# A change to a kernel

A Trainium2 kernel in raw Bass. Each change is traced through the code before it is run; then its result is given, and at the end why.

## The inputs

From the reference program:

~~~python
D_MODEL = 2048
BATCH = 1
SEQ = 256
DEPTH = 1
MEM_LEN = 256
A_HEAD_DIM = 128
A_HEADS = D_MODEL // 256
A_KV_HEADS = A_HEADS // 4
A_GROUP = A_HEADS // A_KV_HEADS
WINDOW = 128
BLOCK = 128
N_BUCKETS = 32
MAX_DISTANCE = 128
B_HEADS = D_MODEL // 512
B_KEY_DIM = 64
B_VAL_DIM = 128
GATE_RANK = 16
GATE_TAU = 16.0
GLA_CHUNK = 16
C_WIDTH = D_MODEL // 4
C_BLOCKS = 4
C_BLOCK_DIM = C_WIDTH // C_BLOCKS
CONV_WIDTH = 4
CONV_LEFT = 2
LRU_C = 8.0
X_HEADS = 4
X_HEAD_DIM = D_MODEL // X_HEADS
D_FF = 4 * D_MODEL
EPS = 1e-6
NEG_INF = -1e30
A_Q = A_HEADS * A_HEAD_DIM
A_KV = A_KV_HEADS * A_HEAD_DIM
B_QK = B_HEADS * B_KEY_DIM
B_V = B_HEADS * B_VAL_DIM
SPLIT_SIZES = (A_Q, A_KV, A_KV, B_QK, B_QK, B_V, B_V, GATE_RANK, GATE_RANK, C_WIDTH, C_WIDTH)
D_IN = sum(SPLIT_SIZES)
D_MIX = A_Q + B_V + C_WIDTH
kernel_name = 'hymba_style_parallel_hybrid_encoder'
~~~

The reference program's inputs, by name, type and shape:

~~~text
x: float32 [1, 256, 2048]
mem: float32 [1, 256, 2048]
rel_bias: float32 [32, 8]
w_in: float32 [1, 2048, 4128]
w_out: float32 [1, 2048, 2048]
attn_sink: float32 [1, 8]
gla_w2_f: float32 [1, 16, 256]
gla_b2_f: float32 [1, 256]
gla_w2_b: float32 [1, 16, 256]
gla_b2_b: float32 [1, 256]
gla_norm: float32 [1, 512]
conv_w: float32 [1, 4, 512]
conv_b: float32 [1, 512]
lru_wa: float32 [1, 2, 4, 128, 128]
lru_ba: float32 [1, 2, 512]
lru_wx: float32 [1, 2, 4, 128, 128]
lru_bx: float32 [1, 2, 512]
lru_lambda: float32 [1, 2, 512]
xq: float32 [1, 2048, 2048]
xk: float32 [1, 2048, 2048]
xv: float32 [1, 2048, 2048]
xo: float32 [1, 2048, 2048]
w_up: float32 [1, 2048, 8192]
w_down: float32 [1, 8192, 2048]
norm_mix_pre: float32 [1, 2048]
norm_mix_post: float32 [1, 2048]
norm_mem: float32 [1, 2048]
norm_x_pre: float32 [1, 2048]
norm_x_post: float32 [1, 2048]
norm_ff_pre: float32 [1, 2048]
norm_ff_post: float32 [1, 2048]
~~~

## The kernel

This version passes the check below. Parts that the changes do not touch are left out, as marked.

~~~python
import math
from contextlib import ExitStack
import numpy as np
import concourse.bass as bass
from concourse import mybir
F32 = mybir.dt.float32
F32R = mybir.dt.float32r
U8 = mybir.dt.uint8
ALU = mybir.AluOpType
ACT = mybir.ActivationFunctionType
AX_X = mybir.AxisListType.X
P = 128
SEQ = 256
MEM = 256
D = 2048
D_IN = 4128
D_FF = 8192
TT = SEQ // P
KC = D // P
NB = 512
UPB = KC // 2
RING = 4
SETS = 4
EPS = 1e-6
A_HEADS, A_KV, A_DIM, WINDOW, N_BUCKETS = 8, 2, 128, 128, 32
B_HEADS, B_KEY, B_VAL, RANK, TAU = 4, 64, 128, 16, 16.0
C_BLKS, TAPS, CONV_LEFT, LRU_C = 4, 4, 2, 8.0
# ... lines 28 to 37 stand in the diff
                  ("gla_b2_f", 2), ("gla_b2_b", 2)):
    ROWS[_name] = (_at, _n)
    _at += _n
# ... lines 41 to 43 left out
def block_chunk(u):
    v = u - UPB * BLK_XO
    if 0 <= v < 2 * UPB:
        early = UPB - 2
        if v < 2 * early:
            return BLK_XO + v // early, v % early
# ... lines 50 to 55 stand in the diff
    ident = np.eye(P, dtype=np.float32)
    rel = np.arange(REL) - (SEQ - 1)
    n = np.abs(rel)
# ... lines 59 to 67 left out
def build_program(nc, t, out):
    ctx = ExitStack()
    with ctx:
        def sb(name, shape, dt=F32):
            return ctx.enter_context(nc.sbuf_tensor(name, shape, dt))
        def sem(name):
            return ctx.enter_context(nc.semaphore(name))
        XAh, XAl = sb("XAh", [P, KC, SEQ], F32R), sb("XAl", [P, KC, SEQ], F32R)
        XBh, XBl = sb("XBh", [P, KC, SEQ], F32R), sb("XBl", [P, KC, SEQ], F32R)
        raw = sb("raw", [P, RING, 2, NB])
        whi, wlo = sb("whi", [P, SETS, 2, NB], F32R), sb("wlo", [P, SETS, 2, NB], F32R)
        stage = sb("stage", [P, 2, TT, NB])
        KTr = sb("KTr", [P, KC * MEM])
        Vr = sb("Vr", [P, TT * D])
        M = sb("M", [P, 11264])
        Abuf = sb("Abuf", [P, 2048])
        ident = sb("ident", [P, P])
# ... lines 85 to 87 left out
        sm = sb("sm", [P, 64])
# ... lines 89 to 98 left out
        x_in = view(KTr, 0, TT, D)
        gate_w = view(KTr, 0, 2, 2 * C_BLKS, P)
        bias = view(KTr, 0, A_HEADS, SEQ + P)
        KT = view(KTr, 0, KC, MEM)
# ... lines 103 to 105 left out
        Vt = view(Vr, 0, TT, D)
# ... lines 107 to 121 left out
        X, Y, gain = view(M, 0, TT, D), view(M, 4096, TT, D), view(M, 8192, D)
# ... lines 123 to 126 left out
        ssq0, sd0, rs0 = sm[:, 0:4], sm[:, 4:8], sm[:, 8:12]
        ssp = sm[:, 12:20].rearrange("p (t n) -> p t n", t=TT)
        vp, sp_, rp = sm[:, 20:22], sm[:, 22:24], sm[:, 24:26]
# ... lines 130 to 134 left out
        def col(name, i):
            return prm[:, ROWS[name][0] + i:ROWS[name][0] + i + 1]
        gp = ctx.enter_context(nc.psum_tensor("gp", [P, 2, TT, NB], F32))
        tp = ctx.enter_context(nc.psum_tensor("tp", [P, 4, NB], F32))
        tpair = tp[:, :, :].rearrange("p (a b) (c n) -> p a (b c) n", a=2, c=2)
        toep = nc.dram_tensor("toep", [P * A_HEADS * REL], F32, kind="Internal").ap()
        raw_landed = [sem(f"raw_landed{i}") for i in range(RING)]
# ... lines 142 to 154 stand in the diff
        wz_hi, wz_lo, z_mm, z_ready, zT_mm, zT_ready = (sem(n) for n in ("wz_hi", "wz_lo", "z_mm", "z_ready", "zT_mm", "zT_ready"))
        ssq_done, var_done, sd_done, rs_done = sem("ssq_done"), sem("var_done"), sem("sd_done"), sem("rs_done")
        blk_T, blk_copied = sem("blk_T"), sem("blk_copied")
        blk_half = sem("blk_half")
        lam_u, lam_e, lam_done = sem("lam_u"), sem("lam_e"), sem("lam_done")
# ... lines 160 to 164 left out
        b_decay, b_prod, b_zero, b_mm, b_AT = (sem(n) for n in ("b_decay", "b_prod", "b_zero", "b_mm", "b_AT"))
        b_sums, b_cross = sem("b_sums"), sem("b_cross")
        b_o, b_sq, b_var, b_sd, b_norm, b_silu, b_T, ob_hi, ob_lo = (sem(n) for n in ("b_o", "b_sq", "b_var", "b_sd", "b_norm", "b_silu", "b_T", "ob_hi", "ob_lo"))
        n_var, n_sd, n_x, n_T, n_hi, n_lo, n_ssq, n_var2, n_sd2 = (sem(n) for n in ("n_var", "n_sd", "n_x", "n_T", "n_hi", "n_lo", "n_ssq", "n_var2", "n_sd2"))
        q_T, q_copied, q_copied2, x_scores, x_max, x_exp, x_prob, x_T, x_PT, x_pv, x_hi, x_lo = (sem(n) for n in (
# ... lines 170 to 175 stand in the diff
            def load_unit(w, row, column, u):
                sp.dma_start(raw[:, u % RING], w[bass.ds(row, 2 * P), bass.ds(column, NB)]
                             .rearrange("(k p) n -> p k n", p=P)).then_inc(raw_landed[u % RING], 16)
            def load_block(w, b, row, column):
                for c in range(UPB):
                    if not (isinstance(b, int) and UPB * b + c < RING):
                        sp.wait_ge(lo_ready, UPB * b + c - RING + 1)
# ... lines 183 to 201 stand in the diff
                load_unit(t["xo"], 2 * P * c, (b - BLK_XO) * NB, u)
            with sp.Fori(2, D // NB) as n:
                load_block(t["xo"], BLK_XO + n, 0, n * NB)
            with sp.Fori(0, QUARTERS) as q:
                for n in range(4):
# ... lines 207 to 217 stand in the diff
                pool.dma_start(Abuf[at:at + n, 0:P], t[name].rearrange("(r c) -> r c", c=P)).then_inc(rows_landed, 16)
            pool.dma_start(wz_raw, t["w_in"][:, COL_Z:COL_Z + 32].rearrange("(k p) n -> p k n", p=P)).then_inc(wz_landed, 16)
            pool.dma_start(onehot, t["onehot"]).then_inc(rel_landed, 16)
# ... lines 221 to 252 left out
            pool.dma_start(X, t["x"].rearrange("(t p) d -> p t d", p=P)).then_inc(x_again, 16)
            pool.dma_start(gain, t["norm_mix_post"].partition_broadcast(P)).then_inc(gain_landed, 16)
            pool.wait_ge(blk_evac, BLK_OUT + 4)
# ... lines 256 to 268 stand in the diff
                    kc = 2 * c + kk
                    for tok in range(TT):
                        xh, xl = Xh[:, kc, tok * P:(tok + 1) * P], Xl[:, kc, tok * P:(tok + 1) * P]
                        o = gp[:, par, tok, :]
                        pe.matmul(o, xh, whi[:, st, kk, :], start=(kc == 0), stop=False)
                        pe.matmul(o, xh, wlo[:, st, kk, :], start=False, stop=False)
                        mm = pe.matmul(o, xl, whi[:, st, kk, :], start=False, stop=(kc == KC - 1))
                mm.then_inc(unit_done, 1)
            def transpose_block(src, pair, done, chunks=4):
                for i in range(chunks):
# ... lines 279 to 295 stand in the diff
                for tok in range(TT):
                    for kc in range(KC):
                        wh, wl = (w[:, :, :].rearrange("p a b -> p (a b)")[:, kc * 32:(kc + 1) * 32] for w in (XBh, XBl))
                        xh, xl = XAh[:, kc, tok * P:(tok + 1) * P], XAl[:, kc, tok * P:(tok + 1) * P]
                        pe.matmul(tp[:, tok, 0:32], xh, wh, start=(kc == 0), stop=False)
                        pe.matmul(tp[:, tok, 0:32], xh, wl, start=False, stop=False)
                        mm = pe.matmul(tp[:, tok, 0:32], xl, wh, start=False, stop=(kc == KC - 1))
# ... lines 303 to 373 left out
            def cross_scores(n):
# ... lines 375 to 378 left out
                for tok in range(TT):
                    for f in range(4):
                        mm = pe.matmul(tp[:, 2, tok * MEM:(tok + 1) * MEM], qx[:, f, tok * P:(tok + 1) * P], KT[:, 4 * n + f, :],
                                       start=(f == 0), stop=(f == 3))
                mm.then_inc(x_scores, 1)
            def cross_transpose(n):
                pe.wait_ge(x_prob, 2 * (n + 1))
                for mt in range(2):
                    for tok in range(TT):
                        mm = pe.transpose(tp[:, 3, mt * SEQ + tok * P:mt * SEQ + (tok + 1) * P], Px[:, tok, mt * P:(mt + 1) * P], ident[:, :])
                mm.then_inc(x_T, 1)
            def cross_pv(n):
                pe.wait_ge(x_PT, n + 1)
                for f in range(4):
                    for mt in range(2):
# ... lines 394 to 408 stand in the diff
                    pe.wait_ge(xT_lo, 2 * c + 2)
                elif u == UPB * BLK_K:
                    pe.wait_ge(mT_lo, KC)
                elif u == U_OUT:
                    pe.wait_ge(oa_lo, 2)
                    pe.wait_ge(ob_lo, 4)
# ... lines 415 to 432 stand in the diff
                    z_product()
                if u == 8:
                    pe.wait_ge(rel_landed, 32)
                    pe.matmul(tp[0:A_HEADS, 2, 0:REL], rel_tab[:, :], onehot, start=True, stop=True).then_inc(rel_mm, 1)
# ... lines 437 to 498 left out
                for n in range(X_HEADS):
                    u0 = U_Q + UPB * n
                    if u == u0 + 9:
# ... lines 502 to 505 left out
                        transpose_block(stage[:, n % 2], 0, q_T)
                    if u == u0 + 10:
                        cross_scores(n)
                    if u == u0 + 13:
# ... lines 510 to 525 stand in the diff
                        pe.wait_ge(h_sq, 4 * q + m + 1)
# ... lines 527 to 532 stand in the diff
                act.wait_ge(raw_landed[slot % RING], landed)
                if not (isinstance(u, int) and u < SETS):
                    act.wait_ge(unit_done, u - SETS + 1)
                nc.scalar.copy(whi[:, slot % SETS], raw[:, slot % RING]).then_inc(hi_ready, 1)
            def chunk_hi(pair, Xh, kc0, gname, done):
# ... lines 538 to 552 stand in the diff
                    act.wait_ge(n_ssq, 2 * k + tok)
                nc.scalar.activation(stage[:, :, :, :].rearrange("p a b n -> p (a b n)"), X[:, tok, :], ACT.Square,
                                     accum_out=ssn[:, tok:tok + 1]).then_inc(n_ssq, 1)
            def next_root(k):
                act.wait_ge(n_var2, k + 1)
                nc.scalar.activation(vn, vn, ACT.Sqrt).then_inc(n_sd2, 1)
            def block_square(b, n, k):
                act.wait_ge(unit_done, block_end(b))
# ... lines 561 to 584 stand in the diff
                    nc.scalar.activation(stage[:, :, :, :].rearrange("p a b n -> p (a b n)"), src, ACT.Square,
                                         accum_out=ssq0[:, i:i + 1]).then_inc(ssq_done, 1)
                if u == 9:
                    act.wait_ge(var_done, 1)
                    nc.scalar.activation(sd0, sd0, ACT.Sqrt).then_inc(sd_done, 1)
# ... lines 590 to 690 left out
                for j in range(6):
                    if u == 8 * j + 14:
                        act.wait_ge(blk_T, j + 1)
                        dst = (cx, cy, kT, qT[:, 0:4], qT[:, 4:8], bqk)[j]
                        nc.scalar.copy(dst[:, 0:2, :], tpair[:, 0, 0:2, :]).then_inc(blk_half, 1)
                for j, at in enumerate((88, 91, 94, 102)):
                    if u == at:
                        act.wait_ge(blk_T, 7 + j)
                        nc.scalar.copy(KT[:, 4 * j:4 * j + 2, :], tpair[:, 1, 0:2, :]).then_inc(blk_half, 1)
                for n in range(4):
                    if u == U_OUT + UPB * n + 11:
# ... lines 702 to 714 stand in the diff
                    u0 = U_Q + UPB * n
                    if u == u0 + 13:
                        act.wait_ge(q_T, n + 1)
                        nc.scalar.copy(qx[:, 0:2, :], tpair[:, 0, 0:2, :]).then_inc(q_copied, 1)
                    if u == u0 + 15:
                        act.wait_ge(x_max, n + 1)
                        for tok in range(TT):
                            nc.scalar.activation(Px[:, tok, :], tp[:, 2, tok * MEM:(tok + 1) * MEM], ACT.Exp,
                                                 bias=nm[:, tok:tok + 1], accum_out=den[:, tok:tok + 1]).then_inc(x_exp, 1)
# ... lines 724 to 740 stand in the diff
                            act.wait_ge(blk_evac, BLK_MLP + 8 * q + n + 1)
# ... lines 742 to 753 stand in the diff
                                         accum_out=ssp[:, tok, n:n + 1]).then_inc(y_sq, 1)
            with act.Fori(0, QUARTERS - 1) as q:
                quarter(q, False)
            quarter(QUARTERS - 1, True)
# ... lines 758 to 763 stand in the diff
            def own(ins):
                steps[0] += 1
                ins.then_inc(dve_step, 1)
                dve.wait_ge(dve_step, steps[0])
            def lo(u, slot):
                dve.wait_ge(hi_ready, u + 1)
                nc.vector.tensor_tensor(wlo[:, slot % SETS], raw[:, slot % RING], whi[:, slot % SETS].bitcast(F32), ALU.subtract) \
                    .then_inc(lo_ready, 1)
            def chunk_lo(pair, Xh, Xl, kc0, gname, hi_sem, hi_base, done):
                for i in range(4):
                    if i % 2 == 0:
                        dve.wait_ge(hi_sem, hi_base + i + 2)
                    nc.vector.scalar_tensor_tensor(out=Xl[:, kc0 + i, :], in0=tpair[:, pair, i, :], scalar=col(gname, kc0 + i),
                                                   in1=Xh[:, kc0 + i, :].bitcast(F32), op0=ALU.mult, op1=ALU.subtract).then_inc(done, 1)
            def evac(b, dst, scale, lo_col=0, hi_col=NB, done=True):
                dve.wait_ge(unit_done, block_end(b))
                for tok in range(TT):
                    ins = nc.vector.tensor_scalar(dst[:, tok, :], gp[:, b % 2, tok, lo_col:hi_col], scale[:, tok:tok + 1], None, ALU.mult)
                if done:
                    ins.then_inc(blk_evac, 1)
            def gain_block(b, n, k):
# ... lines 785 to 816 stand in the diff
            def next_rsqrt(k):
                dve.wait_ge(n_sd2, k + 1)
                own(nc.vector.reciprocal(rn, vn))
                if k == 0:
# ... lines 821 to 833 stand in the diff
                if u == 8:
                    dve.wait_ge(prm_T, 2)
                    nc.vector.tensor_copy(prm[:, KC:N_ROWS], tp[:, 0, KC:N_ROWS]).then_inc(prm_ready, 1)
                    dve.wait_ge(prm_ready, 2)
# ... lines 838 to 844 stand in the diff
                    dve.wait_ge(sd_done, 1)
                    own(nc.vector.reciprocal(rs0, sd0))
                    own(nc.vector.tensor_scalar(rbq, rs0[:, 0:2], B_KEY ** -0.5, None, ALU.mult))
# ... lines 848 to 1033 left out
                if u == 99:
                    for i in range(4):
                        if i % 2 == 0:
                            dve.wait_ge(ob_hi, i + 2)
                        nc.vector.scalar_tensor_tensor(out=XAl[:, 8 + i, :], in0=tpair[:, 0, i, :], scalar=col("gla_norm", i),
                                                       in1=XAh[:, 8 + i, :].bitcast(F32), op0=ALU.mult, op1=ALU.subtract).then_inc(ob_lo, 1)
                for j, at in enumerate((88, 91, 94, 102)):
                    if u == UPB * (BLK_K + j) + 11:
                        dve.wait_ge(blk_T, 5 + j)
                        evac(BLK_K + j, stage[:, j % 2], rs0[:, 2:4])
# ... lines 1044 to 1062 stand in the diff
                for n in range(X_HEADS):
                    u0 = U_Q + UPB * n
                    if u == u0 + 11:
# ... lines 1066 to 1081 left out
                    if u == u0 + 18:
                        dve.wait_ge(x_T, n + 1)
                        nc.vector.tensor_copy(PTx, tp[:, 3, :].rearrange("p (m n) -> p m n", m=2)).then_inc(x_PT, 1)
                    if u == u0 + 20:
# ... lines 1086 to 1103 stand in the diff
                        if c == UPB * n + 11:
                            dve.wait_ge(unit_done, UPB * (b + n + 1))
                            for tok in range(TT):
                                ins = nc.vector.tensor_scalar(stage[:, n % 2, tok, :], gp[:, n % 2, tok, :], rn[:, tok:tok + 1], 0.0, ALU.mult, ALU.max)
# ... lines 1108 to 1114 stand in the diff
                            add_down(b + 4 + n, n)
                        if last and c == 4 * UPB + UPB * n + 13:
                            final_gain(n)
            def add_down(b, n):
                dve.wait_ge(unit_done, UPB * (b + 1))
                for tok in range(TT):
                    ins = nc.vector.tensor_tensor(Y[:, tok, NB * n:NB * (n + 1)], gp[:, n % 2, tok, :], Y[:, tok, NB * n:NB * (n + 1)], ALU.add)
                ins.then_inc(blk_evac, 1)
                dve.wait_ge(blk_evac, b + 1)
            def final_gain(n):
                dve.wait_ge(gain_landed, 48)
                for tok in range(TT):
                    dst = Y[:, tok, NB * n:NB * (n + 1)] if n < 3 else stage[:, 1, tok, :]
                    if n < 3:
                        dve.wait_ge(y_sq, 2 * n + tok + 1)
                    ins = nc.vector.tensor_tensor(dst, Y[:, tok, NB * n:NB * (n + 1)], gain[:, NB * n:NB * (n + 1)], ALU.mult)
                own(ins)
# ... lines 1132 to 1146 stand in the diff
def kernel(**inputs):
    import concourse.bacc as bacc
    from concourse.bass_utils import run_bass_kernel_spmd
# ... lines 1150 to 1165 left out
~~~

## The check

Each version is built for the chip and then run in the instruction-level simulator with its race detector on. The run must end, and the outputs must be finite and agree with the reference within bounds. A version can fail by a data race, a semaphore race, a deadlock, NaN or inf, wrong values, a read of memory that it has not written, or a refusal by the build. The simulator fills memory that was never written with NaN and refuses most reads of bytes that still belong to an earlier tile.

## Change 1, to the kernel above

~~~diff
--- before.py
+++ after.py
@@ -28,10 +28,12 @@
 X_HEADS, X_DIM = 4, 512
 COL_AQ, COL_AK, COL_BQ, COL_BV, COL_BG, COL_Z, COL_CX, COL_CY = 0, 1024, 1536, 2048, 2560, 3072, 3104, 3616
 IN_BLOCKS = [COL_CX, COL_CY, COL_AK, COL_AQ, COL_AQ + NB, COL_BQ, COL_BV, COL_BG]
-BLK_K, BLK_V, BLK_OUT, BLK_Q, BLK_XO, BLK_MLP = 8, 12, 16, 20, 24, 28
+BLK_K, BLK_V, BLK_OUT, BLK_V_LAST, BLK_Q, BLK_XO, BLK_MLP = 8, 12, 15, 19, 20, 24, 28
 QUARTERS = 4
 U_OUT, U_Q, U_XO, U_MLP = UPB * BLK_OUT, UPB * BLK_Q, UPB * BLK_XO, UPB * BLK_MLP
 UPQ = 8 * UPB
+HALF = NB // 2
+LEAD = UPB
 ROWS, _at = {}, 0
 for _name, _n in (("norm_mix_pre", 16), ("norm_mem", 16), ("norm_x_pre", 16), ("norm_ff_pre", 16), ("gla_norm", 4),
                   ("conv_w", 16), ("conv_b", 4), ("lru_ba", 8), ("lru_bx", 8), ("lru_lambda", 8),
@@ -50,6 +52,8 @@
         v -= 2 * early
         return BLK_XO + v // 2, early + v % 2
     return u // UPB, u % UPB
+def v_block(n):
+    return BLK_V + n if n < X_HEADS - 1 else BLK_V_LAST
 def block_end(b):
     return UPB * (b + 1) - (2 if isinstance(b, int) and b == BLK_XO else 0)
 def constants():
@@ -142,13 +146,16 @@
         hi_ready, lo_ready, unit_done = sem("hi_ready"), sem("lo_ready"), sem("unit_done")
         blk_evac = sem("blk_evac")
         sq_read = sem("sq_read")
-        x_landed = [sem(f"x_landed{j}") for j in range(4)]
+        x_landed = [sem(f"x_landed{j}") for j in range(UPB)]
         mem_landed, ident_landed, rows_landed, wz_landed = (sem(n) for n in ("mem_landed", "ident_landed", "rows_landed", "wz_landed"))
         row0_landed = sem("row0_landed")
         rel_landed, masks_landed, sink_landed, w2_landed = (sem(n) for n in ("rel_landed", "masks_landed", "sink_landed", "w2_landed"))
         gatew_landed, toep_written, bias_landed = sem("gatew_landed"), sem("toep_written"), sem("bias_landed")
         x_again, gain_landed, out_stored = sem("x_again"), sem("gain_landed"), sem("out_stored")
         tab_set = sem("tab_set")
+        tok1_gained = sem("tok1_gained")
+        y_added, rp_final, y_scaled, y_sum = (sem(n) for n in ("y_added", "rp_final", "y_scaled", "y_sum"))
+        pe_warm = sem("pe_warm")
         prm_T, prm_ready, rel_mm, rel_ready = sem("prm_T"), sem("prm_ready"), sem("rel_mm"), sem("rel_ready")
         xT, xT_hi, xT_lo = sem("xT"), sem("xT_hi"), sem("xT_lo")
         mT, mT_hi, mT_lo = sem("mT"), sem("mT_hi"), sem("mT_lo")
@@ -170,6 +177,12 @@
             "q_T", "q_copied", "q_copied2", "x_scores", "x_max", "x_exp", "x_prob", "x_T", "x_PT", "x_pv", "x_hi", "x_lo"))
         y_zero, h_sq, h_T, h_hi, h_lo, y_sq, y_out = (sem(n) for n in ("y_zero", "h_sq", "h_T", "h_hi", "h_lo", "y_sq", "y_out"))
         dve_step = sem("dve_step")
+        DVE_TILES, POOL_TILES = ((0, 0), (1, 0), (2, 0), (3, 0), (3, 1)), ((0, 1), (1, 1), (2, 1))
+        out_d = out.rearrange("(t p) d -> p t d", p=P)
+        def store(engine, j, tok):
+            engine.dma_start(out_d[:, tok, NB * j:NB * (j + 1)], Y[:, tok, NB * j:NB * (j + 1)]).then_inc(out_stored, 16)
+        def half_bank(h):
+            return tpair[:, h // 2 % 2, 2 * (h % 2):2 * (h % 2) + 2, :]
         block = ctx.enter_context(nc.Block())
         @block.sync
         def _(sp):
@@ -183,19 +196,26 @@
                     load_unit(w, row + 2 * P * c, column, c)
             w_in = t["w_in"]
             x_d = t["x"].rearrange("(t p) d -> p t d", p=P)
-            sp.dma_start(ident[:, :], t["ident"]).then_inc(ident_landed, 16)
-            for j in range(4):
-                sp.dma_start(x_in[:, :, NB * j:NB * (j + 1)], x_d[:, :, NB * j:NB * (j + 1)]).then_inc(x_landed[j], 16)
-                load_unit(w_in, 2 * P * j, IN_BLOCKS[0], j)
+            def load_x(h):
+                sp.dma_start(x_in[:, :, HALF * h:HALF * (h + 1)], x_d[:, :, HALF * h:HALF * (h + 1)]).then_inc(x_landed[h], 16)
+            for u, halves in enumerate(((0,), (1,), (2, 3), (4, 5))):
+                for h in halves:
+                    load_x(h)
+                load_unit(w_in, 2 * P * u, IN_BLOCKS[0], u)
+            for h in (6, 7):
+                load_x(h)
             sp.dma_start(mem_in, t["mem"].rearrange("(t p) d -> p t d", p=P)).then_inc(mem_landed, 16)
             for c in range(RING, UPB):
                 sp.wait_ge(lo_ready, c - RING + 1)
                 load_unit(w_in, 2 * P * c, IN_BLOCKS[0], c)
             for b in range(1, 8):
                 load_block(w_in, b, 0, IN_BLOCKS[b])
-            for b0, w in ((BLK_K, t["xk"]), (BLK_V, t["xv"]), (BLK_OUT, t["w_out"]), (BLK_Q, t["xq"])):
-                with sp.Fori(0, D // NB) as n:
+            for b0, w, blocks in ((BLK_K, t["xk"], 4), (BLK_V, t["xv"], 3), (BLK_OUT, t["w_out"], 4)):
+                with sp.Fori(0, blocks) as n:
                     load_block(w, b0 + n, 0, n * NB)
+            load_block(t["xv"], BLK_V_LAST, 0, 3 * NB)
+            with sp.Fori(0, D // NB) as n:
+                load_block(t["xq"], BLK_Q + n, 0, n * NB)
             for u in range(U_XO, U_XO + 2 * UPB):
                 b, c = block_chunk(u)
                 sp.wait_ge(lo_ready, u - RING + 1)
@@ -207,11 +227,10 @@
                     load_block(t["w_up"], BLK_MLP + 8 * q + n, 0, q * D + n * NB)
                 for n in range(4):
                     load_block(t["w_down"], BLK_MLP + 8 * q + 4 + n, q * D, n * NB)
-            out_d = out.rearrange("(t p) d -> p t d", p=P)
-            for j in range(4):
-                sp.wait_ge(y_out, 2 * (j + 1))
-                sp.dma_start(out_d[:, :, NB * j:NB * (j + 1)], Y[:, :, NB * j:NB * (j + 1)]).then_inc(out_stored, 16)
-            sp.wait_ge(out_stored, 4 * 16)
+            for i, (j, tok) in enumerate(DVE_TILES):
+                sp.wait_ge(y_out, i + 1)
+                store(sp, j, tok)
+            sp.wait_ge(out_stored, (len(DVE_TILES) + len(POOL_TILES)) * 16)
         @block.gpsimd
         def _(pool):
             for name, (at, n) in list(ROWS.items())[1:]:
@@ -256,13 +275,20 @@
             pool.dma_start(gain, t["norm_x_post"].partition_broadcast(P)).then_inc(gain_landed, 16)
             pool.wait_ge(blk_evac, BLK_XO + 4)
             pool.dma_start(gain, t["norm_ff_post"].partition_broadcast(P)).then_inc(gain_landed, 16)
-            pool.wait_ge(n_x, 16)
+            pool.wait_ge(n_x, 32)
             pool.memset(Y, 0.0).then_inc(y_zero, 1)
+            for i, (j, tok) in enumerate(POOL_TILES):
+                pool.wait_ge(y_scaled, i + 1)
+                v = Y[:, tok, NB * j:NB * (j + 1)]
+                nc.gpsimd.tensor_tensor(v, v, X[:, tok, NB * j:NB * (j + 1)], ALU.add).then_inc(y_sum, 1)
         @block.tensor
         def _(pe):
             def unit(b, u, c, par, Xh, Xl):
                 if c == 0 and not (isinstance(b, int) and b < 2):
                     pe.wait_ge(blk_evac, b - 1)
+                for k, b0 in enumerate((BLK_OUT, BLK_XO)):
+                    if c == 0 and isinstance(b, int) and b0 + 2 <= b < b0 + 6:
+                        pe.wait_ge(sq_read, 8 * k + 2 * (b - b0 - 1))
                 pe.wait_ge(lo_ready, u + 1)
                 st = (u if isinstance(u, int) else c) % SETS
                 for kk in range(2):
@@ -279,17 +305,23 @@
                     for tok in range(TT):
                         mm = pe.transpose(tpair[:, pair, i, tok * P:(tok + 1) * P], src[:, tok, i * P:(i + 1) * P], ident[:, :])
                 mm.then_inc(done, 1)
-            def x_chunk(j):
-                pe.wait_ge(x_landed[j], 16)
-                if j >= 2:
-                    pe.wait_ge(xT_lo, 4 * (j - 1))
-                transpose_block(x_in[:, :, NB * j:NB * (j + 1)], j % 2, xT)
+            def transpose_half(src, h, tok, done):
+                for i in range(2):
+                    at = HALF * h + i * P
+                    mm = pe.transpose(half_bank(h)[:, i, tok * P:(tok + 1) * P], src[:, tok, at:at + P], ident[:, :])
+                if done is not None:
+                    mm.then_inc(done, 1)
+            def x_half(h):
+                pe.wait_ge(x_landed[h], 16)
+                if h >= 4:
+                    pe.wait_ge(xT_lo, 2 * (h - 3))
+                for tok in range(TT):
+                    transpose_half(x_in, h, tok, xT if tok == TT - 1 else None)
             pe.wait_ge(ident_landed, 16)
             pe.wait_ge(row0_landed, 16)
             pe.transpose(tp[:, 3, 0:KC], rows[0:KC, :], ident[0:KC, 0:KC]).then_inc(prm_T, 1)
-            x_chunk(0)
-            pe.wait_ge(prm_ready, 1)
-            x_chunk(1)
+            x_half(0)
+            x_half(1)
             def z_product():
                 pe.wait_ge(wz_lo, 1)
                 pe.wait_ge(prm_ready, 2)
@@ -394,15 +426,12 @@
                         mm = pe.matmul(tpair[:, 1, f, :], Vt[:, mt, n * X_DIM + f * P:n * X_DIM + (f + 1) * P], PTx[:, mt, :],
                                        start=(mt == 0), stop=(mt == 1))
                 mm.then_inc(x_pv, 1)
-            def next_chunk(k, j):
-                if j >= 2:
-                    pe.wait_ge(n_lo, KC * k + 4 * (j - 1))
+            def next_half(k, h):
+                if h >= 4:
+                    pe.wait_ge(n_lo, KC * k + 2 * (h - 3))
                 for tok in range(TT):
-                    pe.wait_ge(n_x, 8 * k + 2 * j + tok + 1)
-                    for i in range(4):
-                        mm = pe.transpose(tpair[:, j % 2, i, tok * P:(tok + 1) * P],
-                                          X[:, tok, NB * j + i * P:NB * j + (i + 1) * P], ident[:, :])
-                mm.then_inc(n_T, 1)
+                    pe.wait_ge(n_x, 16 * k + 2 * h + tok + 1)
+                    transpose_half(X, h, tok, n_T if tok == TT - 1 else None)
             for u in range(U_MLP):
                 b, c = block_chunk(u)
                 if b == 0:
@@ -415,18 +444,15 @@
                     pe.wait_ge(oc_lo, 1)
                 elif b in (BLK_XO, BLK_XO + 1) and c % 2 == 0:
                     pe.wait_ge(x_lo, 2 * (c // 2 + 1))
-                if u == U_Q:
-                    next_chunk(0, 0)
-                    next_chunk(0, 1)
                 if b == BLK_Q:
                     pe.wait_ge(n_lo, 2 * c + 2)
-                Xh, Xl = (XBh, XBl) if BLK_K <= b < BLK_OUT or BLK_Q <= b < BLK_XO else (XAh, XAl)
+                Xh, Xl = (XBh, XBl) if BLK_K <= b < BLK_OUT or b == BLK_V_LAST or b >= BLK_XO else (XAh, XAl)
                 unit(b, u, c, b % 2, Xh, Xl)
-                if u in (U_Q, U_Q + 1):
-                    next_chunk(0, 2 + u - U_Q)
-                if u in (0, 1):
-                    x_chunk(2 + u)
-                if u == 4:
+                if U_Q - 6 <= u < U_Q + 2:
+                    next_half(0, u - (U_Q - 6))
+                if u < 6:
+                    x_half(2 + u)
+                if u == 6:
                     pe.wait_ge(rows_landed, 16 * (len(ROWS) - 1))
                     pe.transpose(tp[:, 0, 0:N_ROWS], rows, ident[0:N_ROWS, 0:N_ROWS]).then_inc(prm_T, 1)
                 if u == 7:
@@ -510,16 +536,19 @@
                         cross_transpose(n)
                     if u == u0 + 15:
                         cross_pv(n)
-            for j in range(4):
-                next_chunk(1, j)
-            with pe.Fori(0, QUARTERS) as q:
-                for c0 in range(UPQ):
+            for i in range(16):
+                mm = pe.transpose(tp[:, 3, 0:P], ident[:, :], ident[:, :])
+            mm.then_inc(pe_warm, 1)
+            next_half(1, 0)
+            next_half(1, 1)
+            def quarter(q, first, last):
+                for c0 in range(first, last):
                     n, c = c0 // UPB, c0 % UPB
-                    if n == 0:
+                    if n in (0, 8):
                         pe.wait_ge(n_lo, KC + 2 * c + 2)
                     if n == 4 and c % 2 == 0:
                         pe.wait_ge(h_lo, 4 * q + c // 2 + 1)
-                    Xh, Xl = (XBh, XBl) if n < 4 else (XAh, XAl)
+                    Xh, Xl = (XBh, XBl) if 4 <= n < 8 else (XAh, XAl)
                     unit(BLK_MLP + 8 * q + n, U_MLP + UPQ * q + c0, c, n % 2, Xh, Xl)
                     if c == 1 and 1 <= n <= 4:
                         m = n - 1
@@ -527,6 +556,14 @@
                         if m >= 2:
                             pe.wait_ge(h_lo, 4 * q + m - 1)
                         transpose_block(stage[:, m % 2], m % 2, h_T)
+            for c in range(LEAD):
+                quarter(0, c, c + 1)
+                if c < 6:
+                    next_half(1, 2 + c)
+            pe.wait_ge(sq_read, 8 * 2)
+            with pe.Fori(0, QUARTERS - 1) as q:
+                quarter(q, LEAD, UPQ + LEAD)
+            quarter(QUARTERS - 1, LEAD, UPQ)
         @block.scalar
         def _(act):
             def hi(u, slot, landed):
@@ -538,15 +575,21 @@
                 for i in range(4):
                     g = col(gname, kc0 + i)
                     nc.scalar.activation(Xh[:, kc0 + i, :], tpair[:, pair, i, :], ACT.Copy, scale=g).then_inc(done, 1)
-            def next_hi(k, gname, chunks):
-                for j in chunks:
-                    act.wait_ge(n_T, 4 * k + j + 1)
-                    chunk_hi(j % 2, XBh, 4 * j, gname, n_hi)
+            def half_hi(h, gname, done):
+                for i in range(2):
+                    g = col(gname, 2 * h + i)
+                    nc.scalar.activation(XAh[:, 2 * h + i, :], half_bank(h)[:, i, :], ACT.Copy, scale=g).then_inc(done, 1)
+            def x_hi_half(h):
+                act.wait_ge(xT, h + 1)
+                half_hi(h, "norm_mix_pre", xT_hi)
+            def next_hi(k, gname, h):
+                act.wait_ge(n_T, 8 * k + h + 1)
+                half_hi(h, gname, n_hi)
             def post_root(k):
                 act.wait_ge(n_var, k + 1)
                 nc.scalar.activation(sp_, vp, ACT.Sqrt).then_inc(n_sd, 1)
             def next_square(k, tok):
-                act.wait_ge(n_x, 8 * (k + 1))
+                act.wait_ge(n_x, 16 * (k + 1))
                 if tok == 0:
                     act.wait_ge(sq_read, 8 * (k + 1))
                 if k + tok > 0:
@@ -561,24 +604,31 @@
                 for tok in range(TT):
                     if k + n + tok > 0:
                         act.wait_ge(sq_read, 8 * k + 2 * n + tok)
+                    if tok == 1:
+                        act.wait_ge(tok1_gained, 4 * k + n + 1)
                     nc.scalar.activation(stage[:, 0, tok, :], gp[:, b % 2, tok, :], ACT.Square, accum_out=ssp[:, tok, n:n + 1]) \
                         .then_inc(sq_read, 1)
+            act.dma_start(ident[:, :], t["ident"]).then_inc(ident_landed, 16)
             act.dma_start(rows[0:KC, :], t["norm_mix_pre"].rearrange("(r c) -> r c", c=P)).then_inc(row0_landed, 16)
+            act.wait_ge(ident_landed, 16)
+            nc.scalar.copy(sm[:, 60:61], ident[:, 0:1])
             act.wait_ge(prm_ready, 1)
-            act.wait_ge(xT, 1)
-            chunk_hi(0, XAh, 0, "norm_mix_pre", xT_hi)
             for u in range(U_MLP):
+                if u < 2:
+                    x_hi_half(u)
+                elif 4 <= u < 10:
+                    x_hi_half(u - 2)
                 hi(u, u, 16 * (u // RING + 1))
-                if u in (0, 1, 2):
-                    j = u + 1
-                    act.wait_ge(xT, j + 1)
-                    chunk_hi(j % 2, XAh, 4 * j, "norm_mix_pre", xT_hi)
-                if u == 3:
+                if u == 5:
                     act.wait_ge(wz_landed, 16)
                     nc.scalar.copy(XBh[:, 0:2, :], wz_raw.rearrange("p a b -> p (a b)")).then_inc(wz_hi, 1)
-                if u in (4, 5, 6, 7):
-                    i = u - 4
-                    act.wait_ge(x_landed[3] if i < 2 else mem_landed, 16)
+                if u in (6, 7, 8, 9):
+                    i = u - 6
+                    if i == 0:
+                        for h in range(UPB):
+                            act.wait_ge(x_landed[h], 16)
+                    if i == 2:
+                        act.wait_ge(mem_landed, 16)
                     if i > 0:
                         act.wait_ge(ssq_done, i)
                     src = (x_in if i < 2 else mem_in)[:, i % 2, :]
@@ -702,13 +752,12 @@
                         block_square(BLK_OUT + n, n, 0)
                     if u == U_XO + (UPB * n + 11 if n else 2 * UPB + 1):
                         block_square(BLK_XO + n, n, 1)
-                if u == U_Q + 3:
+                if u == U_Q - 4:
                     post_root(0)
-                    next_hi(0, "norm_x_pre", (0, 1, 2))
-                if u == U_Q + 4:
-                    next_hi(0, "norm_x_pre", (3,))
-                if u in (U_Q + 5, U_Q + 6):
-                    next_square(0, u - U_Q - 5)
+                if U_Q - 1 <= u < U_Q + 7:
+                    next_hi(0, "norm_x_pre", u - (U_Q - 1))
+                if u in (U_Q + 6, U_Q + 7):
+                    next_square(0, u - (U_Q + 6))
                 if u == U_Q + 8:
                     next_root(0)
                 for n in range(X_HEADS):
@@ -724,17 +773,30 @@
                     if u == u0 + 20:
                         act.wait_ge(x_pv, n + 1)
                         for a in range(2):
-                            nc.scalar.copy(XAh[:, 4 * n + 2 * a:4 * n + 2 * a + 2, :], tpair[:, 1, 2 * a:2 * a + 2, :]).then_inc(x_hi, 1)
-            for c in range(4):
-                hi(U_MLP + c, c, 16 * (U_MLP // RING + 1))
+                            nc.scalar.copy(XBh[:, 4 * n + 2 * a:4 * n + 2 * a + 2, :], tpair[:, 1, 2 * a:2 * a + 2, :]).then_inc(x_hi, 1)
+                if u == U_MLP - UPB:
+                    act.wait_ge(sd_done, 1)
+                    act.wait_ge(x_exp, 2 * X_HEADS)
+                    nc.scalar.activation(sm[:, 61:62], sd0[:, 0:1], ACT.Sqrt)
+            def hi_lead(c):
+                hi(U_MLP + c, c, 16 * ((U_MLP + c) // RING + 1))
+            for c in range(3):
+                hi_lead(c)
             block_square(BLK_XO + 3, 3, 1)
+            hi_lead(3)
             post_root(1)
-            next_hi(1, "norm_ff_pre", range(4))
+            next_hi(1, "norm_ff_pre", 0)
+            next_hi(1, "norm_ff_pre", 1)
+            for c in range(4, LEAD):
+                next_hi(1, "norm_ff_pre", c - 2)
+                hi_lead(c)
+            for h in (6, 7):
+                next_hi(1, "norm_ff_pre", h)
             for tok in range(TT):
                 next_square(1, tok)
             next_root(1)
             def quarter(q, last):
-                for c in range(SETS, UPQ if last else UPQ + SETS):
+                for c in range(LEAD, UPQ if last else UPQ + LEAD):
                     hi(U_MLP + UPQ * q + c, c, 16 * (U_MLP // RING + UPQ // RING * q + c // RING + 1))
                     for n in range(4):
                         if c == UPB * n + 11:
@@ -742,12 +804,15 @@
                             nc.scalar.activation(stage[:, n % 2], stage[:, n % 2], ACT.Square).then_inc(h_sq, 1)
                         if c == UPB * n + 14:
                             act.wait_ge(h_T, 4 * q + n + 1)
-                            nc.scalar.copy(XAh[:, 4 * n:4 * n + 4, :], tpair[:, n % 2]).then_inc(h_hi, 1)
+                            nc.scalar.copy(XBh[:, 4 * n:4 * n + 4, :], tpair[:, n % 2]).then_inc(h_hi, 1)
                         if last and n < 3 and c == 4 * UPB + UPB * n + 11:
                             final_square(n)
             def final_square(n):
-                act.wait_ge(blk_evac, BLK_MLP + 8 * 3 + 4 + n + 1)
+                if n < 3:
+                    act.wait_ge(blk_evac, BLK_MLP + 8 * 3 + 4 + n + 1)
                 for tok in range(TT):
+                    if n == 3:
+                        act.wait_ge(y_added, tok + 1)
                     if n + tok > 0:
                         act.wait_ge(y_sq, 2 * n + tok)
                     nc.scalar.activation(stage[:, 0, tok, :], Y[:, tok, NB * n:NB * (n + 1)], ACT.Square,
@@ -758,6 +823,13 @@
             final_square(3)
             act.wait_ge(n_var, 3)
             nc.scalar.activation(sp_, vp, ACT.Sqrt).then_inc(n_sd, 1)
+            act.wait_ge(rp_final, 1)
+            for j, tok in POOL_TILES:
+                v = Y[:, tok, NB * j:NB * (j + 1)]
+                nc.scalar.activation(v, v, ACT.Copy, scale=rp[:, tok:tok + 1]).then_inc(y_scaled, 1)
+            for i, (j, tok) in enumerate(POOL_TILES):
+                act.wait_ge(y_sum, i + 1)
+                store(act, j, tok)
         @block.vector
         def _(dve):
             steps = [0]
@@ -785,32 +857,41 @@
                 dve.wait_ge(gain_landed, 16 * (k + 1))
                 dve.wait_ge(unit_done, block_end(b))
                 if k == 1 and n == 0:
-                    dve.wait_ge(n_x, 8)
-                for tok in range(TT):
-                    dve.wait_ge(sq_read, 8 * k + 2 * n + tok + 1)
+                    dve.wait_ge(n_x, 16)
+                for tok in (1, 0):
+                    if tok == 0:
+                        dve.wait_ge(sq_read, 8 * k + 2 * n + 1)
                     ins = nc.vector.tensor_tensor(Y[:, tok, NB * n:NB * (n + 1)], gp[:, b % 2, tok, :], gain[:, NB * n:NB * (n + 1)], ALU.mult)
+                    if tok == 1:
+                        ins.then_inc(tok1_gained, 1)
                 ins.then_inc(blk_evac, 1)
             def post_norm(k):
                 own(nc.vector.reduce_sum(vp, ssp, AX_X))
                 nc.vector.tensor_scalar(vp, vp, 1.0 / D, EPS, ALU.mult, ALU.add).then_inc(n_var, 1)
                 dve.wait_ge(n_sd, k + 1)
                 own(nc.vector.reciprocal(rp, sp_))
-            def residual(j, dst, done):
+            def residual(h):
+                c0, c1 = HALF * h, HALF * (h + 1)
                 for tok in range(TT):
-                    nc.vector.scalar_tensor_tensor(out=dst[:, tok, NB * j:NB * (j + 1)], in0=Y[:, tok, NB * j:NB * (j + 1)],
-                                                   scalar=rp[:, tok:tok + 1], in1=X[:, tok, NB * j:NB * (j + 1)],
-                                                   op0=ALU.mult, op1=ALU.add).then_inc(done, 1)
+                    nc.vector.scalar_tensor_tensor(out=X[:, tok, c0:c1], in0=Y[:, tok, c0:c1], scalar=rp[:, tok:tok + 1],
+                                                   in1=X[:, tok, c0:c1], op0=ALU.mult, op1=ALU.add).then_inc(n_x, 1)
             def next_residual(k):
                 if k == 0:
                     dve.wait_ge(x_again, 16)
                 dve.wait_ge(blk_evac, (BLK_OUT if k == 0 else BLK_XO) + 4)
+                dve.wait_ge(sq_read, 8 * (k + 1))
                 post_norm(k)
-                residual(0, X, n_x)
-            def next_lo(k, gname, chunks):
-                for j in chunks:
-                    if j < 3:
-                        residual(j + 1, X, n_x)
-                    chunk_lo(j % 2, XBh, XBl, 4 * j, gname, n_hi, KC * k + 4 * j, n_lo)
+                residual(0)
+            def half_lo(h, gname, hi_sem, hi_base, done):
+                dve.wait_ge(hi_sem, hi_base + 2 * h + 2)
+                for i in range(2):
+                    kc = 2 * h + i
+                    nc.vector.scalar_tensor_tensor(out=XAl[:, kc, :], in0=half_bank(h)[:, i, :], scalar=col(gname, kc),
+                                                   in1=XAh[:, kc, :].bitcast(F32), op0=ALU.mult, op1=ALU.subtract).then_inc(done, 1)
+            def x_lo_half(h):
+                half_lo(h, "norm_mix_pre", xT_hi, 0, xT_lo)
+            def next_lo(k, gname, h):
+                half_lo(h, gname, n_hi, KC * k, n_lo)
             def next_var(k):
                 dve.wait_ge(n_ssq, 2 * (k + 1))
                 nc.vector.tensor_scalar(vn, ssn, 1.0 / D, EPS, ALU.mult, ALU.add).then_inc(n_var2, 1)
@@ -821,13 +902,13 @@
                     own(nc.vector.tensor_scalar(rq, rn, X_DIM ** -0.5, None, ALU.mult))
             dve.wait_ge(prm_T, 1)
             nc.vector.tensor_copy(prm[:, 0:KC], tp[:, 3, 0:KC]).then_inc(prm_ready, 1)
-            chunk_lo(0, XAh, XAl, 0, "norm_mix_pre", xT_hi, 0, xT_lo)
             for u in range(U_MLP):
+                if u < 2:
+                    x_lo_half(u)
+                elif 4 <= u < 10:
+                    x_lo_half(u - 2)
                 lo(u, u)
-                if u in (0, 1, 2):
-                    j = u + 1
-                    chunk_lo(j % 2, XAh, XAl, 4 * j, "norm_mix_pre", xT_hi, 4 * j, xT_lo)
-                if u == 3:
+                if u == 5:
                     dve.wait_ge(wz_hi, 1)
                     nc.vector.tensor_tensor(XBl[:, 0:2, :].rearrange("p a b -> p (a b)"), wz_raw.rearrange("p a b -> p (a b)"),
                                             XBh[:, 0:2, :].rearrange("p a b -> p (a b)").bitcast(F32), ALU.subtract).then_inc(wz_lo, 1)
@@ -838,7 +919,7 @@
                 if u == 7:
                     dve.wait_ge(masks_landed, 16)
                     own(nc.vector.tensor_copy(masks[:, :, :], masks_raw))
-                if u == 8:
+                if u == 9:
                     dve.wait_ge(ssq_done, 4)
                     nc.vector.tensor_scalar(sd0, ssq0, 1.0 / D, EPS, ALU.mult, ALU.add).then_inc(var_done, 1)
                 if u == 10:
@@ -1044,19 +1125,21 @@
                     if u == at:
                         dve.wait_ge(blk_half, 7 + j)
                         nc.vector.tensor_copy(KT[:, 4 * j + 2:4 * j + 4, :], tpair[:, 1, 2:4, :]).then_inc(blk_copied, 1)
-                    if u == UPB * (BLK_V + j) + 11:
-                        evac(BLK_V + j, Vt[:, :, NB * j:NB * (j + 1)], rs0[:, 2:4])
+                    if u == UPB * v_block(j) + 11:
+                        evac(v_block(j), Vt[:, :, NB * j:NB * (j + 1)], rs0[:, 2:4])
                 for n in range(4):
                     if u == U_OUT + UPB * n + 11:
                         gain_block(BLK_OUT + n, n, 0)
                     if u == U_XO + (UPB * n + 11 if n else 2 * UPB + 1):
                         gain_block(BLK_XO + n, n, 1)
-                if u == U_Q + 3:
+                if U_Q - 1 <= u < U_Q + 7:
+                    next_lo(0, "norm_x_pre", u - (U_Q - 1))
+                if u == U_Q - 4:
                     next_residual(0)
-                    next_lo(0, "norm_x_pre", (0, 1, 2))
-                if u == U_Q + 4:
-                    next_lo(0, "norm_x_pre", (3,))
-                if u == U_Q + 7:
+                for at, h in ((-3, 1), (-3, 2), (-2, 3), (-2, 4), (-1, 5), (0, 6), (1, 7)):
+                    if u == U_Q + at:
+                        residual(h)
+                if u == U_Q + 8:
                     next_var(0)
                 if u == U_Q + 9:
                     next_rsqrt(0)
@@ -1086,18 +1169,29 @@
                         for a in range(2):
                             dve.wait_ge(x_hi, 2 * n + a + 1)
                             k0 = 4 * n + 2 * a
-                            nc.vector.tensor_tensor(XAl[:, k0:k0 + 2, :], tpair[:, 1, 2 * a:2 * a + 2, :], XAh[:, k0:k0 + 2, :].bitcast(F32),
+                            nc.vector.tensor_tensor(XBl[:, k0:k0 + 2, :], tpair[:, 1, 2 * a:2 * a + 2, :], XBh[:, k0:k0 + 2, :].bitcast(F32),
                                                     ALU.subtract).then_inc(x_lo, 1)
-            for c in range(4):
+            for c in range(3):
                 lo(U_MLP + c, c)
             gain_block(BLK_XO + 3, 3, 1)
             next_residual(1)
-            next_lo(1, "norm_ff_pre", range(4))
+            residual(1)
+            next_lo(1, "norm_ff_pre", 0)
+            residual(2)
+            lo(U_MLP + 3, 3)
+            next_lo(1, "norm_ff_pre", 1)
+            residual(3)
+            for c in range(4, LEAD):
+                next_lo(1, "norm_ff_pre", c - 2)
+                residual(c)
+                lo(U_MLP + c, c)
+            for h in (6, 7):
+                next_lo(1, "norm_ff_pre", h)
             next_var(1)
             next_rsqrt(1)
             dve.wait_ge(y_zero, 1)
             def quarter(q, last):
-                for c in range(SETS, UPQ if last else UPQ + SETS):
+                for c in range(LEAD, UPQ if last else UPQ + LEAD):
                     lo(U_MLP + UPQ * q + c, c)
                     b = BLK_MLP + 8 * q
                     for n in range(4):
@@ -1108,7 +1202,7 @@
                             ins.then_inc(blk_evac, 1)
                         if c == UPB * n + 14:
                             dve.wait_ge(h_hi, 4 * q + n + 1)
-                            nc.vector.tensor_tensor(XAl[:, 4 * n:4 * n + 4, :], tpair[:, n % 2], XAh[:, 4 * n:4 * n + 4, :].bitcast(F32),
+                            nc.vector.tensor_tensor(XBl[:, 4 * n:4 * n + 4, :], tpair[:, n % 2], XBh[:, 4 * n:4 * n + 4, :].bitcast(F32),
                                                     ALU.subtract).then_inc(h_lo, 1)
                             dve.wait_ge(h_lo, 4 * q + n + 1)
                         if c == 4 * UPB + UPB * n + 11:
@@ -1132,15 +1226,25 @@
             with dve.Fori(0, QUARTERS - 1) as q:
                 quarter(q, False)
             quarter(QUARTERS - 1, True)
-            add_down(BLK_MLP + 31, 3)
-            final_gain(3)
+            last_block = slice(3 * NB, 4 * NB)
+            dve.wait_ge(unit_done, UPB * (BLK_MLP + 32))
+            for tok in range(TT):
+                v = Y[:, tok, last_block]
+                nc.vector.tensor_tensor(v, gp[:, 1, tok, :], v, ALU.add).then_inc(y_added, 1)
+            for tok in range(TT):
+                dve.wait_ge(y_added, tok + 1)
+                ins = nc.vector.tensor_tensor(stage[:, 1, tok, :], Y[:, tok, last_block], gain[:, last_block], ALU.mult)
+            own(ins)
             dve.wait_ge(y_sq, 8)
-            post_norm(2)
-            for j in range(4):
-                for tok in range(TT):
-                    v = Y[:, tok, NB * j:NB * (j + 1)]
-                    nc.vector.scalar_tensor_tensor(out=v, in0=v if j < 3 else stage[:, 1, tok, :], scalar=rp[:, tok:tok + 1],
-                                                   in1=X[:, tok, NB * j:NB * (j + 1)], op0=ALU.mult, op1=ALU.add).then_inc(y_out, 1)
+            own(nc.vector.reduce_sum(vp, ssp, AX_X))
+            nc.vector.tensor_scalar(vp, vp, 1.0 / D, EPS, ALU.mult, ALU.add).then_inc(n_var, 1)
+            dve.wait_ge(n_sd, 3)
+            nc.vector.reciprocal(rp, sp_).then_inc(rp_final, 1)
+            dve.wait_ge(rp_final, 1)
+            for j, tok in DVE_TILES:
+                v = Y[:, tok, NB * j:NB * (j + 1)]
+                nc.vector.scalar_tensor_tensor(out=v, in0=v if j < 3 else stage[:, 1, tok, :], scalar=rp[:, tok:tok + 1],
+                                               in1=X[:, tok, NB * j:NB * (j + 1)], op0=ALU.mult, op1=ALU.add).then_inc(y_out, 1)
 _INS = ["x", "mem", "rel_bias", "w_in", "w_out", "attn_sink", "gla_w2_f", "gla_b2_f", "gla_w2_b", "gla_b2_b", "gla_norm", "conv_w",
         "conv_b", "lru_wa", "lru_ba", "lru_wx", "lru_bx", "lru_lambda", "xq", "xk", "xv", "xo", "w_up", "w_down", "norm_mix_pre",
         "norm_mix_post", "norm_mem", "norm_x_pre", "norm_x_post", "norm_ff_pre", "norm_ff_post"]
~~~

### Trace

**1. The diff in order.**
- Constants: BLK_OUT 16→15, BLK_V_LAST=19, HALF=256, LEAD=8, `v_block`. Derived: U_OUT=120, U_Q=160, U_XO=192, U_MLP=224.
- Semaphores: x_landed ×8, tok1_gained, y_added, rp_final, y_scaled, y_sum, pe_warm. Helpers: `store`, `half_bank`.
- SP: x in eight halves, ident moved to ACT, loads in order K(4), V(3), OUT(4), V last, Q; stores by tile.
- Pool: n_x 16→32, three final adds.
- PE: sq_read waits, half transposes, XA/XB swapped, warm transposes, a lead of 8 units.
- ACT/DVE: half hi/lo, gain order 1,0, residual halves, new lead, split tail.

**2. Half banks.** `tpair` is [P,2,4,256], and `half_bank(h)` takes a=h//2%2 and rows 2*(h%2) onward, which is the whole bank h%4. Halves 0..3 occupy banks 0..3; half 4 returns to bank 0 and waits `xT_lo, 2 * (h - 3)` = 2, which is half 0 consumed. Half 7 waits 8, half 3 consumed. DVE reads after `hi_base + 2 * h + 2`, so ACT has left that bank.

**3. Start-up: does a cycle form?** PE transposes halves 0 and 1, then half 2+u after unit u (u<6). Unit c needs xT_lo 2c+2.
- Units 0 and 1 need halves 0 and 1, done at ACT/DVE u=0,1.
- Unit 2 needs half 2, done at DVE u=4 before lo(4). ACT reaches it after hi(3), and xT 3 follows unit 0.
- Unit 4 needs half 4 at u=6, preceded by hi(5), which needs unit_done 2; xT 5 follows unit 2.
- Unit 7 needs half 7 at u=9, preceded by hi(8), which needs unit_done 5; xT 8 follows unit 5.

At DVE u=8, `prm_T, 2` comes from PE after unit 6, which needs half 6, done at the head of DVE u=8. No cycle.
The first prm copy reads bank 3. PE dropped its prm_ready wait, but half 3 is transposed only after unit 1, whose xT_lo 4 comes later on DVE than that copy. Closed.
The prm transpose at u=6 takes bank 0; unit 6 waited xT_lo 14, past half 4. z_product at u=7 follows xT_lo 16.
ssq runs at ACT u=6..9 and var at DVE u=9; ACT waits var_done later in its own u=9. ssq_done 4 precedes it. Closed.

**4. Hidden users.** Pool lines 221 to 252, which refill KTr over x_in, are left out, as are the producers of oa_lo and oc_lo. xT now counts 8 where it counted 4; whether a hidden wait names it cannot be seen. xT_lo and xT_hi still end at 16. Nothing is settled against the version there.

**5. Is gp overwritten while still being squared?** PE at b=17 waits `sq_read` 2 and blk_evac 16, so block 15 is done. At b=20 it is 8 and 19. For XO, b=26 waits 10 and b=28 (q=0 an int) waits 14; block 29 sits behind `pe.wait_ge(sq_read, 8 * 2)`.
Within a block, DVE reads tok 1 while ACT squares tok 0. ACT's tok 1 waits `tok1_gained` 4k+n+1, and DVE's tok 0 waits sq_read 8k+2n+1. Each token is its own bank, so the two engines never share one, as the Trainium skill's PSUM page requires. Neither first step waits on the other.
block_end(24)=198, though chunks 6 and 7 of block 24 end at unit_done 206. The square follows hi(209), which waits unit_done 206, and DVE's lo(209) follows that hi. Safe.

**6. blk_evac counts.** DVE evacuates 14 at u=123, 15..18 at u=131..155, 19 at u=163, and 20 onward from u=171, in block order. Pool's BLK_OUT+4=19 means block 18 is gained. Block 21 waits 20, reached at u=163. V's last quarter feeds only cross_pv(3), behind x_PT.

**7. Operand buffers.** V last (units 152..159) reads XB while OUT reads XA. `half_hi` for k=0 writes XAh after n_T≥1, issued after unit 154; OUT's last XA read is unit 151, and matmuls complete in order. Q then reads XA. Cross output goes to XB after x_pv(0), past block 19. XO reads XB. k=1 rewrites XA after n_T 9, past unit 191. MLP h goes to XB after h_T; the transpose at c0=9 follows the preceding quarter's down units. The lead n=8 picks XA. All consistent.

**8. Next norm, k=0.** PE at u=154 waits n_x 2, produced at DVE u=156; hi(156) needs unit_done 153 and 155 are done. u=155 needs residual 1 (DVE 157; hi needs 154). u=158, half 4, needs n_lo 2 from DVE u=159; hi(159) needs 156. u=160, half 6, needs n_lo 6 from u=161; hi needs 158. Unit 167 needs n_lo 16, at DVE u=166, where hi needs 163. No cycle.
next_square overwrites stage at u=166,167. DVE's next stage write at 171 follows next_var's n_ssq 2.

**9. k=1 lead.** The warm transposes write bank 3. Its last readers precede x_lo, which PE waited on. DVE runs lo 224..226, gain, residuals 0 and 1, next_lo 0, residual 2, lo 227, next_lo 1.
- PE unit c=0 needs n_lo 18 and lo_ready 225; then half 2.
- DVE c=4 takes half 2, residual 4, lo 228; hi(228) needs unit_done 225, already there.
- c=7 takes half 5, transposed after unit 3; hi(231) needs 228.
- Halves 6 and 7 follow units 4 and 5.

post_root(1) follows hi(227), which needs unit_done 224 and load lo_ready 224. Closed.

**10. Quarters.** c runs 8..71, or 8..63 in the last. add_down 3 falls at 67; relus at 11..35. PE n=8, c=0 waits 35+8q, reached at c=59; next n=1 waits 36+8q, reached at 67. Slots and landed values continue modulo 4.

**11. Tail.** Pool's memset waits n_x 32, after the last Y read in residual 7, and DVE waits y_zero. The last block increments y_added; ACT squares behind it; y_sq reaches 8 before DVE overwrites Y's column 3. ACT scales three tok-1 tiles after rp_final, Pool adds after y_scaled, and the store waits y_sum. GpSimd operands are SBUF only. Eight stores give 128; SP waits 128. DVE and Pool tiles are disjoint and cover all eight.

**12. New operands.** sm[:,60:62] fits the 64 columns; lines 130 to 134 are left out, so any clash is unseen. sd0 is written before the Sqrt. DVE takes one PSUM input each time. No SBUF is added.

**13. Weighing.** No printed line yields a fault. The riskiest new access is ACT's early rewriting of XAh for k=0, closed by `act.wait_ge(n_T, 8 * k + h + 1)`. The residual doubt lies in the unseen Pool waits and in work timed before U_OUT=120. The forecast is a pass.

Verdict before the run: it passes the check (chance of passing: 83 in 100).

### Result

The version passed the check.

## Why change 1 passed

A near version failed with a data race:

~~~text
PsumBankConflict: PSUM bank conflict (core 0): PE WRITE(gp) and the earlier Activation READ(gp) both use PSUM bank 1, partitions 0-31, and nothing orders them: the earlier instruction is Activation instruction #405 and engine PE is only synchronized with Activation instructions through #404.
Prior Instruction I-7938 : ACT Activation wait:S[tok1_gained]>=5 out=[dt.float32@stage_set+512:[[2048, 128], [1, 512]], dt.float32@sm_set+16:[[64, 128], [1, 1]]] in=[dt.float32@gp_set+512:[[2048, 128], [1, 512]], 0, 1, 0] func=ActivationFunctionType.Square  update:S[sq_read]++1
[cut]
~~~

From that version to this one:

~~~diff
--- before.py
+++ after.py
@@ -287,4 +287,7 @@
                 if c == 0 and not (isinstance(b, int) and b < 2):
                     pe.wait_ge(blk_evac, b - 1)
+                for k, b0 in enumerate((BLK_OUT, BLK_XO)):
+                    if c == 0 and isinstance(b, int) and b0 + 2 <= b < b0 + 6:
+                        pe.wait_ge(sq_read, 8 * k + 2 * (b - b0 - 1))
                 pe.wait_ge(lo_ready, u + 1)
                 st = (u if isinstance(u, int) else c) % SETS
@@ -558,4 +561,5 @@
                 if c < 6:
                     next_half(1, 2 + c)
+            pe.wait_ge(sq_read, 8 * 2)
             with pe.Fori(0, QUARTERS - 1) as q:
                 quarter(q, LEAD, UPQ + LEAD)
~~~

The weak place is `gain_block`. It now takes token 1 first, and only its token 0 step waits, on `sq_read, 8 * k + 2 * n + 1`. So `blk_evac` no longer covers ACT's token 1 square, which waits `tok1_gained` and runs after the token 1 gain. In the kernel before the change, each token's gain waited for its own square, so `blk_evac` covered both.

The near version's message shows this. ACT #405, with `tok1_gained` >= 5 (k=1, n=0), reads gp bank 1, which is block 24, token 1. PE was ordered only through #404, likely the token 0 square. The PE write is likely block 26, which has the same parity. Its first unit, 208, waits `blk_evac` 25 and `lo_ready` 209, while the square is issued after `hi(209)`; neither wait reaches it.

The added `pe.wait_ge(sq_read, 8 * k + 2 * (b - b0 - 1))` gives 10 for block 26, so both squares of block 24 are finished first.

The deciding rule, from the message and the Trainium skill's PSUM page, is that two engines must be ordered on one bank and quadrant.

The trace in hindsight. The forecast was right. Step 5 decided it: it recounted the waits as 2 and 8 for blocks 17 and 20, 10 and 14 for blocks 26 and 28, and set the two tokens in separate banks. Step 13 named the rewriting of XAh as the riskiest access; the near run points instead at the gp square of step 5. Steps 4 and 12 left open the unseen Pool waits, the producers of oa_lo and oc_lo, and a clash in `sm`; the pass settles these for the simulator, while the chip was not run.

To carry over. When a change reorders two engines' reads of a PSUM bank, check that the semaphore that frees the bank for the next matmul still follows the last reader of every token, above all where the step that raises that semaphore no longer waits for the block's last square.
